# A change to a kernel

A Trainium2 kernel in raw Bass. Each change is traced through the code before it is run; then its result is given, and at the end why.

## The inputs

From the reference program:

~~~python
D_MODEL = 1024
BATCH = 1
SEQ = 256
DEPTH = 2
N_EVEN = (DEPTH + 1) // 2
N_ODD = DEPTH // 2
D_PLE = 256
D_FF = 2816
EPS = 1e-6
N_NORMS = 5
NEG_BIG = -1e30
F_MIN = 1e-6
LB_MAX = 0.999
A_HEADS = 8
A_HEAD_DIM = 64
A_WIDTH = A_HEADS * A_HEAD_DIM
A_CHUNK = 128
B_HEADS = 4
B_KEY_DIM = 128
B_VAL_DIM = 128
B_KW = B_HEADS * B_KEY_DIM
B_VW = B_HEADS * B_VAL_DIM
B_CHUNK = 64
EVEN_IN = 2 * A_WIDTH + 2 * B_KW + 2 * B_VW
EVEN_OUT = A_WIDTH + B_VW
C_HEADS = 8
C_NOPE = 128
C_ROPE = 64
C_V = 128
C_QK = C_NOPE + C_ROPE
Q_LORA = 384
KV_LORA = 256
ODD_IN = Q_LORA + KV_LORA + C_ROPE
ATTN_BLOCK = 128
ROPE_THETA = 10000.0
ATTN_SCALE = C_QK ** -0.5
DEPTH_2 = 1
ATTN_HEADS = 6
ATTN_HEAD_DIM = 64
ATTN_WIDTH = ATTN_HEADS * ATTN_HEAD_DIM
MOBA_BLOCK = 256
MOBA_TOPK = 3
MOBA_QUERY_CHUNK = 64
SSD_HEADS = 6
SSD_HEAD_DIM = 64
SSD_WIDTH = SSD_HEADS * SSD_HEAD_DIM
SSD_GROUPS = 2
SSD_STATE = 128
SSD_CONV = 4
SSD_CHUNK = 128
XBC_WIDTH = SSD_WIDTH + 2 * SSD_GROUPS * SSD_STATE
def setup_inputs(seed=0):
    out = dict(first_inputs(seed))
    for name, value in second_inputs(seed + 1).items():
        if name != "x":
            out[name + "_2"] = value
    return out
def setup_inputs(seed=0):
    import zlib
    import numpy as np
    out = dict(_drawn_inputs(seed))
    spreads = {}
    factors = {'gmlp_v_norm': 8.0,
     'gmlp_b_s': 8.0,
     'hgrn_out_norm': 8.0,
     'mla_q_a_norm': 8.0,
     'mla_kv_a_norm': 8.0,
     'mla_q_norm': 8.0,
     'mla_k_norm': 8.0,
     'conv_b_2': 7.12,
     'd_skip_2': 23.657,
     'ssd_norm_2': 15.111,
     'norm_ffn_2': 2.918,
     'norm_mix_2': 3.086,
     'dt_bias_2': 2.812,
     'a_log_2': 3.428,
     'pool_scale_2': 8.0}
    for name, (base, spread) in spreads.items():
        noise = np.random.default_rng([zlib.crc32(name.encode()), seed]).standard_normal(out[name].shape)
        drawn = base * np.exp(spread * noise) if base else spread * noise
        out[name] = __import__('jax').numpy.asarray(drawn.astype(out[name].dtype))
    for name, factor in factors.items():
        out[name] = (out[name] * factor).astype(out[name].dtype)
    return out
~~~

## The kernel

This version passes the check below. Parts that the changes do not touch are left out, as marked.

~~~python
import math
from contextlib import ExitStack
import concourse.bass as bass
from concourse import mybir
class Steps:
    def __init__(self, sem, names, calls=1):
        self.sem, self.names, self.calls, self.said = sem, names, calls, 0
    def after(self, name, call=0):
        return call * len(self.names) + self.names.index(name) + 1
    def done(self, instruction, name, call=0):
        self.said += 1
        assert self.said == self.after(name, call), (name, self.names[(self.said - 1) % len(self.names)])
        instruction.then_inc(self.sem, 1)
def build_block(nc, io, out):
    f32, f32r, i32 = mybir.dt.float32, mybir.dt.float32r, mybir.dt.int32
    ALU, ACT, AX = mybir.AluOpType, mybir.ActivationFunctionType, mybir.AxisListType
    P = 128
    T, D = io["x"].shape[1:]
    TT = T // P
    KT = D // P
    FF = io["ffn_w_gate"].shape[3]
    HC = 256
    NCH = FF // HC
    EPS = 1e-6
    assert T == 256 and D == 1024 and FF % HC == 0
    SLOT = 2048
    RING = 3
# ... lines 28 to 37 left out
    for name in PLAN:
        call_base.append([])
        bank_base.append([])
        for c, n in enumerate(FEATURES_OF[name]):
# ... lines 42 to 46 left out
    ROWS_A = 115
    CONVW, CONVB, ROWS_B = 0, 28, 35
    with ExitStack() as stack:
        def sb(name, shape, dt=f32):
            return stack.enter_context(nc.sbuf_tensor(name, shape, dt))
        def sem(name):
            return stack.enter_context(nc.semaphore(name))
        SPARE = 10240
        raw = sb("raw", [P, RING, SLOT])
        wh = sb("wh", [P, RING, SLOT], f32r)
        wl = sb("wl", [P, RING, SLOT], f32r)
        x = sb("x_rows", [P, TT, D])
        xn = sb("xn", [P, TT, D])
        hth = sb("hth", [P, KT, T], f32r)
        htl = sb("htl", [P, KT, T], f32r)
        silu_g = sb("silu_g", [P, TT, HC])
        prod = sb("prod", [P, TT, HC])
        prod_h = sb("prod_h", [P, 2, T], f32r)
        prod_l = sb("prod_l", [P, 2, T], f32r)
        r_diag = silu_g[:, 0, :].rearrange("p (t n) -> p t n", t=TT)
        ident = sb("ident", [P, P])
        rows_a = sb("rows_a", [P, P])
        rows_b = sb("rows_b", [P, P])
        cols = sb("cols", [P, ROWS_A])
        conv_cols = sb("conv_cols", [P, ROWS_B])
        r_row = sb("r_row", [P, T])
        ones = sb("ones", [P, P])
        mean_sq = sb("mean_sq", [P, TT])
        rstd = sb("rstd", [P, TT])
        minus_half = sb("minus_half", [P, 16])
        p_high = sb("p_high", [P, 2, T], f32r)
        p_low = sb("p_low", [P, 2, T], f32r)
# ... lines 79 to 82 left out
        vnorm = sb("vnorm", [P, 512])
        onorm = sb("onorm", [P, 128])
        qk_norm = sb("qk_norm", [P, 2, 64])
        ssd_gain = sb("ssd_gain", [P, 384])
        pool_gain = sb("pool_gain", [P, 256])
        dt_bias = sb("dt_bias", [P, 6])
        a_log = sb("a_log", [P, 6])
        d_skip = sb("d_skip", [P, 6])
        inv_freq = sb("inv_freq", [P, 32])
        pos_i = sb("pos_i", [P, TT], i32)
        lb = sb("lb", [P, 3, 4])
        with ExitStack() as lower:
# ... lines 95 to 101 stand in the diff
        raw_loaded = [sem(f"raw_loaded{r}") for r in range(RING)]
        first_loaded = [sem(f"first_loaded{j}") for j in range(2)]
        first_high = sem("first_high")
        first_low = sem("first_low")
# ... lines 106 to 112 stand in the diff
        ident_ready = sem("ident_ready")
        consts_ready = sem("consts_ready")
        cols_turned = sem("cols_turned")
        cols_ready = sem("cols_ready")
        x_ready = sem("x_ready")
# ... lines 118 to 148 left out
        def load_slot(sp, n, pieces):
            if n >= RING:
                sp.wait_ge(split_ready, n - RING + 1)
            assert len(pieces) == 2
            for dst, src in pieces:
                sp.dma_start(dst, src).then_inc(raw_loaded[n % RING], 16)
        def raw_view(n, k, w):
            return raw[:, n % RING, 0:k * w].rearrange("p (k n) -> p k n", k=k)
        width = [SLOT] * total
        for s, name in enumerate(PLAN):
# ... lines 159 to 165 left out
                    width[base[s] + 4 + j] = 4 * 262
        spare = {base[s] + u: u for s in range(1, len(PLAN)) if PLAN[s - 1] == "ple" for u in range(2)}
        def high_of(n):
            return spare_h[:, spare[n], :] if n in spare else wh[:, n % RING, :]
        def low_of(n):
# ... lines 171 to 195 stand in the diff
              .then_inc(split_ready, 1)
        class Ahead:
            def __init__(self, split):
                self.split, self.n = split, 0
            def through(self, eng, n):
                while self.n <= min(n, total - 1):
                    self.split(eng, self.n)
                    self.n += 1
            def before(self, eng, n):
                self.through(eng, n + RING - 1)
        act_ahead, dve_ahead = Ahead(split_high), Ahead(split_low)
        def take_slot(pe, n):
            pe.wait_ge(split_ready, n + 1)
# ... lines 209 to 217 left out
        def high_by(pe, s, c, banks_n):
            pe.wait_ge(cols_high, bank_base[s][c] + banks_n)
        def by_rows(outs, k, n, kk, w, first, last, off=0, cols_n=None):
            c = cols_n or w
            a, b = wh[:, n % RING, kk * w + off:kk * w + off + c], wl[:, n % RING, kk * w + off:kk * w + off + c]
            for tt in range(TT):
                m = product(outs[tt], hth[:, k, tt * P:(tt + 1) * P], htl[:, k, tt * P:(tt + 1) * P], a, b, first, last)
            return m
        def by_columns(o, k, n, kk, w, off, first, last):
            c = kk * w + off
            a, b = high_of(n)[:, c:c + P], low_of(n)[:, c:c + P]
            nc.tensor.matmul(o, b, hth[:, k, :], start=first, stop=False)
            nc.tensor.matmul(o, a, hth[:, k, :], start=False, stop=False)
            return nc.tensor.matmul(o, a, htl[:, k, :], start=False, stop=last)
        def project_out(pe, s, c, n, by_halves=True, rest=None, order=(0, 1, 2, 3)):
            for j in range(4):
                take_slot(pe, n + j)
                turned_by(pe, s, c, j + 1)
# ... lines 236 to 238 left out
                for i, (kk, half, tt) in enumerate(pieces):
                    k, at = 2 * order[j] + kk, kk * D + half * 512
                    m = product(bank(4 + 2 * tt + half), hth[:, k, tt * P:(tt + 1) * P], htl[:, k, tt * P:(tt + 1) * P],
                                wh[:, (n + j) % RING, at:at + 512], wl[:, (n + j) % RING, at:at + 512], j + kk == 0, j + kk == 4)
# ... lines 243 to 247 left out
        def load_square(sp, n, w, order=(0, 1, 2, 3)):
            v = w.rearrange("(k p) n -> p k n", p=P)
            for s, b in enumerate(order):
# ... lines 251 to 257 left out
        def rows_product(pe, n, outs, first_of=None, halfway=None, after_k=None):
            for half in range(2):
                take_slot(pe, n + half)
                for kk in range(4):
                    if first_of is not None and kk % 2 == 0:
                        turned_by(pe, first_of, 0, 2 * half + kk // 2 + 1)
# ... lines 264 to 270 left out
        def columns_product(pe, n, outs, w, first_of=None, halfway=None):
            for half in range(2):
                take_slot(pe, n + half)
                for kk in range(4):
                    if first_of is not None and kk % 2 == 0:
                        turned_by(pe, first_of, 0, 2 * half + kk // 2 + 1)
                    for j, o in enumerate(outs):
# ... lines 278 to 281 left out
        def turn_bank(b, n_k, src, to):
            for k in range(2 * b, min(2 * b + 2, n_k)):
                for tt in range(TT):
                    at = (k % 2) * T + tt * P
                    m = nc.tensor.transpose(ps[:, to, at:at + P], src[:, tt, k * P:(k + 1) * P], ident[:, :])
# ... lines 287 to 293 stand in the diff
        def turn_act(act, s, c, n_k, gain=None, banks=(0, 1, 2, 3), dst=None, part=None, order=(0, 1, 2, 3)):
            dst = hth if dst is None else dst
            for i in range(*(part or (0, (n_k + 1) // 2))):
                b = order[i]
                act.wait_ge(turned, bank_base[s][c] + i + 1)
                for k in range(2 * b, min(2 * b + 2, n_k)):
                    o = (k % 2) * T
                    g = 1.0 if gain is None else cols[:, gain + k:gain + k + 1]
                    m = nc.scalar.activation(dst[:, k, :], ps[:, banks[b], o:o + T], ACT.Copy, scale=g)
                m.then_inc(cols_high, 1)
        def turn_dve(dve, s, c, n_k, gain=None, banks=(0, 1, 2, 3), dst=None, dst_h=None, part=None, order=(0, 1, 2, 3)):
            dst = htl if dst is None else dst
            dst_h = hth if dst_h is None else dst_h
            for i in range(*(part or (0, (n_k + 1) // 2))):
                b = order[i]
                dve.wait_ge(cols_high, bank_base[s][c] + i + 1)
                for k in range(2 * b, min(2 * b + 2, n_k)):
                    o = (k % 2) * T
                    g = 1.0 if gain is None else cols[:, gain + k:gain + k + 1]
                    m = nc.vector.scalar_tensor_tensor(out=dst[:, k, :], in0=ps[:, banks[b], o:o + T], scalar=g,
                                                       in1=dst_h[:, k, :].bitcast(f32), op0=ALU.mult, op1=ALU.subtract)
                m.then_inc(cols_low, 1)
# ... lines 316 to 321 left out
        def turn_tile(pe, s, tt, u):
            pe.wait_ge(x_ready, 4 * (s - 1) + 2 * tt + u + 1)
            for k in range(4 * u, 4 * u + 4):
                m = nc.tensor.transpose(tile_turned(tt, u, k), x[:, tt, k * P:(k + 1) * P], ident[:, :])
            m.then_inc(turned, 1)
        def tile_act(act, s, tt, u, gain):
            act.wait_ge(turned, bank_base[s][0] + 2 * tt + u + 1)
            for k in range(4 * u, 4 * u + 4):
                m = nc.scalar.activation(hth[:, k, tt * P:(tt + 1) * P], tile_turned(tt, u, k), ACT.Copy,
                                         scale=cols[:, gain + k:gain + k + 1])
# ... lines 332 to 334 left out
        def tile_dve(dve, s, tt, u, gain):
            for k in range(4 * u, 4 * u + 4):
# ... lines 337 to 340 left out
                m = nc.vector.scalar_tensor_tensor(out=htl[:, k, tt * P:(tt + 1) * P], in0=tile_turned(tt, u, k),
                                                   scalar=cols[:, gain + k:gain + k + 1], in1=hth[:, k, tt * P:(tt + 1) * P].bitcast(f32),
                                                   op0=ALU.mult, op1=ALU.subtract)
# ... lines 344 to 346 left out
        def tile_by(pe, s, tt, k):
            if k == 0:
                pe.wait_ge(pair_low, TT * ples[s - 1] + tt + 1)
            if k in (2, 4):
                turned_by(pe, s, 0, 2 * tt + k // 4 + 1)
        def tile_high_by(pe, s, tt, k):
            if k == 0:
                pe.wait_ge(pair_high, TT * ples[s - 1] + tt + 1)
            else:
                high_by(pe, s, 0, 2 * tt + k // 4 + 1)
        def turned_by(pe, s, c, banks_n):
            pe.wait_ge(cols_low, bank_base[s][c] + banks_n)
        def half_tile(pe, s, tt, u):
            pe.wait_ge(x_ready, 4 * (s - 1) + 2 * tt + u + 1)
            for k in range(4 * u, 4 * u + 4):
                m = nc.tensor.transpose(ps[:, 2 * tt + u, (k % 4) * P:(k % 4 + 1) * P], x[:, tt, k * P:(k + 1) * P], ident[:, :])
            m.then_inc(turned, 1)
        def half_tile_act(act, s, tt, u, gain):
            act.wait_ge(turned, bank_base[s][0] + 2 * tt + u + 1)
            for k in range(4 * u, 4 * u + 4):
                m = nc.scalar.activation(hth[:, k, tt * P:(tt + 1) * P], ps[:, 2 * tt + u, (k % 4) * P:(k % 4 + 1) * P], ACT.Copy,
                                         scale=cols[:, gain + k:gain + k + 1])
# ... lines 369 to 371 left out
        def half_tile_dve(dve, s, tt, u, gain):
# ... lines 373 to 376 left out
            for k in range(4 * u, 4 * u + 4):
                m = nc.vector.scalar_tensor_tensor(out=htl[:, k, tt * P:(tt + 1) * P], in0=ps[:, 2 * tt + u, (k % 4) * P:(k % 4 + 1) * P],
                                                   scalar=cols[:, gain + k:gain + k + 1], in1=hth[:, k, tt * P:(tt + 1) * P].bitcast(f32),
                                                   op0=ALU.mult, op1=ALU.subtract)
            m.then_inc(cols_low, 1)
# ... lines 382 to 391 stand in the diff
                act_ahead.through(act, base[s] + 1)
            elif gain is not None:
                turn_act(act, s, 0, KT, gain, banks, part=(0, 2))
# ... lines 395 to 401 stand in the diff
                nc.scalar.activation(xn[:, tt, :], x[:, tt, :], ACT.Square, scale=1 / math.sqrt(D),
                                     accum_out=mean_sq[:, tt:tt + 1]).then_inc(sq_ready, 1)
        def norm_tiles_act(act, s, gain):
            for u in range(2):
                tile_act(act, s, 1, u, gain)
# ... lines 407 to 415 left out
            return 0 < s < len(PLAN) and PLAN[s] == "ffn" and PLAN[s - 1] != "ple"
        def turn_ahead(pe, s):
            if turned_ahead(s):
                for b in range(2):
                    turn_x(pe, s, b, FFN_BANKS[b])
# ... lines 421 to 430 stand in the diff
                dve_ahead.through(dve, base[s] + 1)
                for u in range(2):
                    half_tile_dve(dve, s, 1, u, gain)
            else:
                if not turned_ahead(s):
                    turn_dve(dve, s, 0, KT, gain, banks, part=(0, 2))
                dve_ahead.through(dve, base[s] + 1)
                turn_dve(dve, s, 0, KT, gain, banks, part=(2, 4))
        def rms(eng, s):
            eng.wait_ge(rstd_ready, TT * (s + 1))
        def rms_diagonals(dve, s, r):
            rms(dve, s)
            for tt in range(TT):
                m = nc.vector.tensor_scalar(r_diag[:, tt, :], ident[:, :], rstd[:, tt:tt + 1], None, ALU.mult)
# ... lines 445 to 454 left out
        def add_result(dve, s, scale):
            following = base[s] + SLOTS_OF[PLAN[s]]
            dve_ahead.through(dve, following)
            for half in range(2):
                if half == 0:
                    dve.wait_ge(half_ready, len([p for p in PLAN[:s] if p != "ple"]) + 1)
                else:
                    dve.wait_ge(weights_used, base[s] + SLOTS_OF[PLAN[s]])
                for tt in range(TT):
                    a = x[:, tt, half * 512:(half + 1) * 512]
                    nc.vector.scalar_tensor_tensor(out=a, in0=bank(4 + 2 * tt + half), scalar=scale, in1=a,
# ... lines 466 to 471 stand in the diff
            d = w_down.rearrange("(k p) n -> p k n", p=P)
            def gate_up(slot, half, c0):
                v = raw_view(slot, 4, 2 * HC)
                return [(v[:, :, 0:HC], g[:, 4 * half:4 * half + 4, bass.ds(c0, HC)]),
                        (v[:, :, HC:2 * HC], u[:, 4 * half:4 * half + 4, bass.ds(c0, HC)])]
            def down(slot, k0):
                v = raw_view(slot, 2, D)
                return [(v[:, j:j + 1, :], d[:, bass.ds(k0 + j, 1), :]) for j in range(2)]
            for j in range(2):
                if n == 0:
# ... lines 482 to 487 stand in the diff
                sp.wait_ge(raw_loaded[0], 32)
            with sp.Fori(0, NCH - 1) as i:
                for j in range(3):
                    sp.wait_ge(split_ready, i * 3 + (n + 2 + j - RING + 1))
                    pieces = gate_up(n + 2 + j, j, i * HC + HC) if j < 2 else down(n + 4, i * 2)
                    for dst, src in pieces:
                        sp.dma_start(dst, src).then_inc(raw_loaded[(n + 2 + j) % RING], 16)
# ... lines 495 to 497 left out
        def ffn_pe(pe, n, s, f):
            def gate_up(place, k, b=0):
                m = by_rows([bank(b), bank(b + 1)], k, place, k % 4, 2 * HC, k == 0, k == KT - 1)
                if k % 4 == 3:
                    m.then_inc(weights_used, 1)
            def down(place, first, last, halfway=None):
# ... lines 504 to 507 left out
                for i, (kk, tt, half) in enumerate(pieces):
                    at = kk * D + half * 512
                    m = product(bank(4 + 2 * tt + half), h[:, tt, kk * P:(kk + 1) * P], l[:, tt, kk * P:(kk + 1) * P],
                                wh[:, place % RING, at:at + 512], wl[:, place % RING, at:at + 512],
# ... lines 512 to 519 left out
            def turn_product(b=2):
                for tt in range(TT):
                    for kk in range(2):
                        at = tt * HC + kk * P
                        m = nc.tensor.transpose(ps[:, b, at:at + P], prod[:, tt, kk * P:(kk + 1) * P], ident[:, :])
                m.then_inc(prod_turned, 1)
            def turn_other_rows():
                pe.wait_ge(rows_loaded, 16 * ROWS_DMAS)
                nc.tensor.transpose(ps[:, 5, 0:ROWS_A], rows_a[0:ROWS_A, :], ident[0:ROWS_A, 0:ROWS_A])
                nc.tensor.transpose(ps[:, 5, P:P + ROWS_B], rows_b[0:ROWS_B, :], ident[0:ROWS_B, 0:ROWS_B]).then_inc(cols_turned, 1)
            def first_by_features(pe):
                if not turned_ahead(s):
# ... lines 532 to 557 stand in the diff
                    elif b in (0, 2) or s == 0:
                        take_slot(pe, n + b // 2)
# ... lines 560 to 568 stand in the diff
                    for u in range(2):
                        take_slot(pe, n + u)
                        w = [slice(kk * 2 * HC, (kk + 1) * 2 * HC) for kk in range(4)]
                        for group in (((0, 1), (2, 3)) if u == 0 else ((4, 5, 6, 7),)):
                            tile_high_by(pe, s, tt, group[0])
                            for k in group:
                                product_high(bank(tt), hth[:, k, t], high_of(n + u)[:, w[k % 4]], low_of(n + u)[:, w[k % 4]], k == 0)
                            tile_by(pe, s, tt, group[0])
                            for k in group:
                                m = product_low(bank(tt), htl[:, k, t], high_of(n + u)[:, w[k % 4]], k == KT - 1)
# ... lines 579 to 583 left out
            def chunk(c, first):
                for half in range(2):
                    pe.wait_ge(split_ready, c * 3 + (n + half))
# ... lines 587 to 589 left out
                pe.wait_ge(split_ready, c * 3 + (n + 2))
# ... lines 591 to 596 left out
            for half in range(2):
                take_slot(pe, n + 2 + half)
# ... lines 599 to 604 left out
            take_slot(pe, n + 4)
# ... lines 606 to 618 left out
            for half in range(2):
                take_slot(pe, n + 3 * c - 1 + half)
# ... lines 621 to 623 left out
            take_slot(pe, n + 3 * c + 1)
            down(n + 3 * c + 1, False, False, turn_last)
            pe.wait_ge(prod_low, (f + 1) * NCH)
            take_slot(pe, n + FFN_SLOTS - 1)
            down(n + FFN_SLOTS - 1, False, True)
        def ffn_act(act, n, s, f):
            def silu(used, b=0):
                act.wait_ge(weights_used, used)
                for tt in range(TT):
                    nc.scalar.activation(silu_g[:, tt, :], ps[:, b + tt, 0:HC], ACT.Silu, scale=rstd[:, tt:tt + 1]).then_inc(silu_ready, 1)
# ... lines 634 to 640 left out
            def high(c):
                act.wait_ge(blocks_moved, c * 16 + f * (NCH - 2) * 16)
                nc.scalar.activation(prod_tiles(prod_h), moved_tiles, ACT.Copy).then_inc(prod_high, 1)
            def high_turned(i, b, to):
                act.wait_ge(prod_turned, 2 * f + i)
                nc.scalar.activation(to[:, :, :], bank(b).rearrange("p (t k) -> p t k", t=TT), ACT.Copy)\
                  .then_inc(prod_high, 1)
            def split(c, j):
                r = (n + j) % RING
                act.wait_ge(raw_loaded[r], c * 32 + 32 * ((n + j) // RING + 1))
                act.wait_ge(weights_used, c * 3 + (n + j - RING + 1))
                nc.scalar.activation(wh[:, r, :], raw[:, r, :], ACT.Copy).then_inc(high_ready, 1)
# ... lines 653 to 659 left out
            if s == 0:
                act.wait_ge(cols_turned, 2)
                nc.scalar.activation(cols[:, MIX2:ROWS_A], ps[:, 5, MIX2:ROWS_A], ACT.Copy).then_inc(cols_ready, 1)
                nc.scalar.activation(conv_cols[:, :], ps[:, 5, P:P + ROWS_B], ACT.Copy).then_inc(cols_ready, 1)
# ... lines 664 to 689 left out
            if s + 1 in ple_of:
                turn_act(act, s + 1, 0, 2, dst=p_high, banks=(3,))
            act_ahead.before(act, n + FFN_SLOTS - 1)
        def ffn_dve(dve, n, s, f):
            def multiply(c, b=0):
                for tt in range(TT):
                    dve.wait_ge(silu_ready, c * TT + (f * NCH * TT + tt + 1))
                    m = nc.vector.scalar_tensor_tensor(out=prod[:, tt, :], in0=ps[:, b + tt, HC:2 * HC], scalar=rstd[:, tt:tt + 1],
# ... lines 698 to 703 left out
            def low(c):
                dve.wait_ge(prod_high, c + (f * NCH + 1))
                nc.vector.tensor_tensor(prod_tiles(prod_l), moved_tiles, prod_tiles(prod_h).bitcast(f32),
                                        ALU.subtract).then_inc(prod_low, 1)
            def low_turned(c, b, to, high):
                dve.wait_ge(prod_high, c + (f * NCH + 1))
                nc.vector.tensor_tensor(to[:, :, :], bank(b).rearrange("p (t k) -> p t k", t=TT),
                                        high[:, :, :].bitcast(f32), ALU.subtract).then_inc(prod_low, 1)
            def split(c, j):
                r = (n + j) % RING
                dve.wait_ge(high_ready, c * 3 + (n + j + 1))
                nc.vector.tensor_tensor(wl[:, r, :], raw[:, r, :], wh[:, r, :].bitcast(f32), ALU.subtract)\
                  .then_inc(split_ready, 1)
# ... lines 717 to 722 left out
            if s == 0:
                dve.wait_ge(cols_ready, 3)
                nc.vector.tensor_tensor(lb[:, 0, :], cols[:, LB:LB + 4], cols[:, LB:LB + 4], ALU.subtract).then_inc(lb_steps, 1)
            multiply(0)
            if s == 0:
# ... lines 728 to 730 left out
                dve_link(dve, nc.vector.tensor_tensor(lb[:, 0, :], lb[:, 2, :], lb[:, 2, :], ALU.subtract))
# ... lines 732 to 753 left out
            if s + 1 in ple_of:
                turn_dve(dve, s + 1, 0, 2, dst=p_low, dst_h=p_high, banks=(3,))
# ... lines 756 to 760 left out
        last_h, last_l = hth[:, KT - 2:KT, :], htl[:, KT - 2:KT, :]
# ... lines 762 to 768 left out
        final_sq = arena[:, 1024:1024 + TT * D].rearrange("p (t n) -> p t n", t=TT)
        last_sq = arena[:, 4096:4097]
# ... lines 771 to 777 left out
        p_rows = arena[:, 0:TT * HC].rearrange("p (t n) -> p t n", t=TT)
        ple_sq = arena[:, 1024:1024 + TT * D].rearrange("p (t n) -> p t n", t=TT)
        gained = arena[:, 5120:5120 + TT * D].rearrange("p (t n) -> p t n", t=TT)
        ple_ms = arena[:, 4096:4096 + 2 * TT]
        ple_warm = arena[:, 4104:4105]
        ple_rs = arena[:, 4100:4100 + TT]
        gain_row = arena[:, 8192:8192 + D]
# ... lines 785 to 795 left out
        def ple_pe(pe, s, l):
# ... lines 797 to 799 left out
            turned_by(pe, s, 0, 1)
            take_slot(pe, n)
            for tt in range(TT):
                for kk in range(2):
                    for half in range(2):
                        c = kk * D + half * 512
                        m = product(bank(2 * tt + half), p_high[:, kk, tt * P:(tt + 1) * P], p_low[:, kk, tt * P:(tt + 1) * P],
                                    wh[:, n % RING, c:c + 512], wl[:, n % RING, c:c + 512], kk == 0, kk == 1)
# ... lines 808 to 811 left out
            turned_by(pe, s, 1, 4)
            def gate_piece(j, kk, half, tt):
                k, at, r = 2 * j + kk, kk * D + half * 512, (n + 1 + j) % RING
                return product(bank(4 + 2 * tt + half), hth[:, k, tt * P:(tt + 1) * P], htl[:, k, tt * P:(tt + 1) * P],
                               wh[:, r, at:at + 512], wl[:, r, at:at + 512], k == 0, k == KT - 1)
            for j in range(2):
                take_slot(pe, n + 1 + j)
# ... lines 819 to 823 left out
            for tt in range(TT):
                for j in (2, 3):
                    take_slot(pe, n + 1 + j)
# ... lines 827 to 829 left out
                    for i, (kk, half) in enumerate(pieces):
# ... lines 831 to 839 left out
            else:
# ... lines 841 to 843 left out
                for _ in range(30):
                    nc.tensor.transpose(ps[:, 4, 0:P], ident[:, :], ident[:, :])
        def ple_act(act, s, l):
            n = base[s]
            turn_act(act, s, 1, KT, GAINS + (5 * l + 3) * KT, PLE_BANKS)
# ... lines 849 to 854 left out
            def part(tt, half):
                return xn[:, tt, half * 512:(half + 1) * 512]
            def sigmoid(tt, half):
# ... lines 858 to 861 left out
                ple_gate.done(nc.scalar.activation(part(tt, half), bank(4 + 2 * tt + half), ACT.Sigmoid, scale=rstd[:, tt:tt + 1]),
                              f"sigmoid{tt}{half}", l)
            def squares(tt, half):
                act.wait_ge(ple_vector.sem, ple_vector.after(f"product{tt}{half}", l))
                at = 2 * tt + half
                ple_gate.done(nc.scalar.activation(ple_sq[:, tt, half * 512:(half + 1) * 512], part(tt, half), ACT.Square,
# ... lines 868 to 896 left out
        def ple_dve(dve, s, l):
            n = base[s]
            turn_dve(dve, s, 1, KT, GAINS + (5 * l + 3) * KT, PLE_BANKS, part=(0, 2))
            dve_ahead.through(dve, n + 1)
            turn_dve(dve, s, 1, KT, GAINS + (5 * l + 3) * KT, PLE_BANKS, part=(2, 4))
# ... lines 902 to 906 left out
            def gain(tt):
                for half in range(2):
                    o = slice(half * 512, (half + 1) * 512)
                    dve.wait_ge(ple_vector.sem, ple_vector.after(f"product{tt}{half}", l))
                    ple_vector.done(nc.vector.tensor_tensor(gained[:, tt, o], xn[:, tt, o], gain_row[:, o], ALU.mult), f"gained{tt}{half}", l)
            def add(tt):
                dve.wait_ge(ple_rstd.sem, ple_rstd.after(f"rstd{tt}", l))
                dve.wait_ge(ple_vector.sem, ple_vector.after(f"gained{tt}1", l))
                for half in range(2):
                    o = slice(half * 512, (half + 1) * 512)
# ... lines 917 to 921 left out
            gain(0)
# ... lines 923 to 927 left out
            gain(1)
# ... lines 929 to 931 left out
        class Arena:
            def __init__(self):
                self.at = 0
            def __call__(self, n, pattern=None, **sizes):
                v = arena[:, self.at:self.at + n]
                self.at += n
                assert self.at <= arena.shape[1], self.at
                return v.rearrange(pattern, **sizes) if pattern else v
        def repeated(v, axis, n):
            v = v.unsqueeze(axis)
            return v.broadcast_to([n if i == axis else d for i, d in enumerate(v.shape)])
# ... lines 943 to 959 left out
        e_z = [ar(H * T, "p (h t) -> p h t", h=H) for _ in LEVELS]
# ... lines 961 to 1712 left out
        def mla_dve(dve, s):
# ... lines 1714 to 1729 left out
            rest, part = 2 * math.pi, 6.28125
            for _ in range(3):
                dve_link(dve, nc.vector.scalar_tensor_tensor(out=m_ang, in0=m_n, scalar=-part, in1=m_ang, op0=ALU.mult, op1=ALU.add))
                rest -= part
                part = math.ldexp(round(math.ldexp(rest, 20)), -20) if _ == 0 else rest
# ... lines 1735 to 1921 left out
        def hybrid_pe(pe, s):
# ... lines 1923 to 2033 left out
            def out_piece(k, half, tts=range(TT)):
                at, r = (k % 2) * D + half * 512, OUT_PLACE[k] % RING
                for tt in tts:
                    c = column.get(k, k)
                    m = product(bank(4 + 2 * tt + half), hth[:, c, tt * P:(tt + 1) * P], htl[:, c, tt * P:(tt + 1) * P],
                                wh[:, r, at:at + 512], wl[:, r, at:at + 512], k == 6, k == 3)
# ... lines 2040 to 2046 left out
            def attn_turn(h):
                pe.wait_ge(HA_ACT.sem, HA_ACT.after(f"probs{h}"))
                for j in range(3):
                    m = nc.tensor.transpose(ps[:, 2, j * P:(j + 1) * P], h_probs[h % 2][:, j * P:(j + 1) * P], ident[:, :])
# ... lines 2051 to 2064 left out
            def attn_rows(j):
                pe.wait_ge(HA_DVE.sem, HA_DVE.after(f"rows{2 * j + 1}"))
                for tt in range(TT):
                    at = T + tt * P
                    m = nc.tensor.transpose(ps[:, 3, at:at + P], xn[:, tt, j * P:(j + 1) * P], ident[:, :])
                HA_PE.done(m, f"rows_turned{j}")
            take_slot(pe, n + 12)
# ... lines 2072 to 2091 left out
            take_slot(pe, n + 13)
# ... lines 2093 to 2107 left out
            take_slot(pe, n + 14)
# ... lines 2109 to 2113 left out
            take_slot(pe, n + 15)
            r = OUT_PLACE[2] % RING
            places = [(column[k], tt, slice((k % 2) * D, (k % 2) * D + 512)) for k in (2, 3) for tt in range(TT)]
            for c, tt, w in places:
                product_high(bank(4 + 2 * tt), hth[:, c, tt * P:(tt + 1) * P], wh[:, r, w], wl[:, r, w], False)
            pe.wait_ge(HA_DVE.sem, HA_DVE.after("rest_low"))
            for c, tt, w in places:
                m = product_low(bank(4 + 2 * tt), htl[:, c, tt * P:(tt + 1) * P], wh[:, r, w], c == column[3])
# ... lines 2122 to 2125 left out
        def hybrid_act(act, s):
# ... lines 2127 to 2132 left out
            for tt in range(TT):
                m = nc.scalar.activation(h_prow[:, tt, :], ps[:, 4 + tt, SH:SH + HC], ACT.Copy, scale=rstd[:, tt:tt + 1])
# ... lines 2135 to 2142 left out
            HY_ACT.done(scaled_rows(h_u[:, :, 1024:1536], 0, ACT.Copy), "u2")
# ... lines 2144 to 2146 left out
            nc.scalar.activation(h_xs, ps[:, 2:4, 0:3 * P], ACT.Copy)
            HY_ACT.done(nc.scalar.activation(h_b, ps[:, 2:4, 3 * P:4 * P], ACT.Copy), "xs_rows")
# ... lines 2149 to 2152 left out
            HY_ACT.done(scaled_rows(h_u[:, :, 0:512], 4, ACT.Copy), "u0")
# ... lines 2154 to 2159 left out
            HY_ACT.done(nc.scalar.activation(h_qkt[:, 0:4, :], ps[:, 0:2, :], ACT.Copy), "qk_cols")
            act.wait_ge(weights_used, n + 12)
            HY_ACT.done(scaled_rows(h_u[:, :, 512:1024], 6, ACT.Copy), "u1")
            act.wait_ge(HY_PE.sem, HY_PE.after("pool_turned"))
            HY_ACT.done(nc.scalar.activation(hth[:, 6:8, :].rearrange("p k t -> p (k t)"), bank(3), ACT.Copy), "pool_high")
            act.wait_ge(HY_PE.sem, HY_PE.after("k_turned"))
            HY_ACT.done(nc.scalar.activation(h_qkt[:, 4:6, :].rearrange("p k t -> p (k t)"), bank(2), ACT.Copy), "k_cols")
# ... lines 2167 to 2173 left out
            def columns(h):
                act.wait_ge(HA_PE.sem, HA_PE.after(f"turned{h}"))
                HA_ACT.done(nc.scalar.activation(h_probs_t[h % 2], bank(2, 3 * P), ACT.Copy), f"columns{h}")
            def row_high(j):
                act.wait_ge(HA_PE.sem, HA_PE.after(f"rows_turned{j}"))
                HA_ACT.done(nc.scalar.activation(hth[:, j, :], ps[:, 3, T:2 * T], ACT.Copy), f"row_high{j}")
# ... lines 2180 to 2189 left out
            HA_ACT.done(nc.scalar.activation(hth[:, 2:4, :].rearrange("p k t -> p (k t)"), bank(0), ACT.Copy), "ssd_high")
            act.wait_ge(HA_PE.sem, HA_PE.after("rest_turned"))
            HA_ACT.done(nc.scalar.activation(hth[:, 4:6, :].rearrange("p k t -> p (k t)"), bank(1), ACT.Copy), "rest_high")
            act_ahead.before(act, n + 15)
        def hybrid_pool(pool, s):
# ... lines 2195 to 2208 left out
            for g, w in enumerate((2, 4, 8, 16)):
# ... lines 2210 to 2219 left out
        def hybrid_dve(dve, s):
# ... lines 2221 to 2225 left out
            def convolve(ks):
                done = {}
                for j in range(CONV):
                    for k in ks:
# ... lines 2230 to 2266 left out
            for g in range(4):
                dst, w = h_sum[g % 2], 2 ** g
                dve_link(dve, nc.vector.tensor_tensor(dst[:, :, PADP:PADP + T], src[:, :, PADP:PADP + T], src[:, :, PADP - w:PADP - w + T], ALU.add))
                rows = slice(64 * (g % 2), 64 * (g % 2) + 64)
                d = h_diff[rows, g // 2, :]
                dve_link(dve, nc.vector.tensor_tensor(d, dst[rows, g // 2, PADP:PADP + T], h_count[rows, g // 2, :], ALU.mult))
                m = nc.vector.tensor_tensor(d, d, h_p[rows, g // 2, PADP:PADP + T], ALU.subtract)
# ... lines 2274 to 2303 left out
            dve_link(dve, nc.vector.tensor_tensor(h_decay, acb, repeated(h_acum, 2, P), ALU.subtract))
# ... lines 2305 to 2319 left out
            def low(k, n_k, src):
                return nc.vector.tensor_tensor(htl[:, k:k + n_k, :].rearrange("p k t -> p (k t)"), src,
                                               hth[:, k:k + n_k, :].bitcast(f32).rearrange("p k t -> p (k t)"), ALU.subtract)
# ... lines 2323 to 2391 left out
        PARAM_ROWS = [(rows_a, GAINS, io["norm_gains"].rearrange("l n (k p) -> (l n k) p", p=P)),
# ... lines 2393 to 2402 left out
        def load_rows(q, which):
            for dst, at, v in which:
                q.dma_start(dst[at:at + v.shape[0], :], v).then_inc(gains_rows_loaded if v is PARAM_ROWS[0][2] else rows_loaded, 16)
# ... lines 2406 to 2413 left out
        ROWS_DMAS, PARAM_DMAS = len(PARAM_ROWS) - 1, 10
        HD = D // 2
        def final_dve(dve):
# ... lines 2417 to 2429 left out
            normed(0, slice(0, D), "rstd0")
            normed(1, slice(0, HD), "rstd1")
            normed(1, slice(HD, D), "rstd1")
        def final_act(act):
            for tt, o, at, name in ((0, slice(0, D), mean_sq[:, 0:1], "0"), (1, slice(0, HD), mean_sq[:, 1:2], "1a"),
                                    (1, slice(HD, D), last_sq, "1b")):
# ... lines 2436 to 2442 left out
                pool_link(pool, nc.gpsimd.tensor_scalar(v, v, EPS, None, ALU.add))
                if tt == 1:
                    pool.wait_ge(FIN_ACT.sem, FIN_ACT.after("square1b"))
                    pool_link(pool, nc.gpsimd.tensor_tensor(v, v, last_sq, ALU.add))
                FIN_POOL.done(nc.gpsimd.tensor_tensor(rstd[:, tt:tt + 1], v, minus_half[:, 0:1], ALU.pow), f"rstd{tt}")
# ... lines 2448 to 2455 stand in the diff
                    even_load(sp, s)
                if name == "mla":
                    mla_load(sp, s)
                if name == "hybrid":
                    hybrid_load(sp, s)
# ... lines 2461 to 2469 left out
            for i, (tt, o) in enumerate(((0, slice(0, D)), (1, slice(0, HD)), (1, slice(HD, D)))):
# ... lines 2471 to 2474 left out
        def _(pool):
            pool_link(pool, nc.gpsimd.memset(ident[:, :], 0.0))
            nc.gpsimd.affine_select(out=ident[:, :], in_=ident[:, :], compare_op=ALU.not_equal, fill=1.0, base=0,
                                    pattern=[[-1, P]], channel_multiplier=1).then_inc(ident_ready, 1)
            pool_link(pool, nc.gpsimd.memset(minus_half[:, :], -0.5))
            for j in range(32):
# ... lines 2481 to 2486 stand in the diff
                    load_repeated(pool)
                if name == "even":
                    even_pool(pool, s)
                if name == "mla":
                    mla_pool(pool, s)
                if name == "hybrid":
                    hybrid_pool(pool, s)
                if name == "ple":
                    ple_pool(pool, s, ples[s])
# ... lines 2496 to 2502 stand in the diff
            for s, name in enumerate(PLAN):
                if name == "even":
                    even_act(act, s)
                if name == "mla":
                    mla_act(act, s)
# ... lines 2508 to 2519 left out
        def _(dve):
            dve.wait_ge(cols_ready, 1)
            dve.wait_ge(consts_ready, 2)
            for s, name in enumerate(PLAN):
# ... lines 2524 to 2532 left out
                    ple_dve(dve, s, ples[s])
                if name == "ffn":
                    ffn_dve(dve, base[s], s, fs[s])
            final_dve(dve)
# ... lines 2537 to 2543 stand in the diff
            for s, name in enumerate(PLAN):
                if name == "even":
                    even_pe(pe, s)
                if name == "mla":
# ... lines 2548 to 2559 left out
def kernel(**inputs):
# ... lines 2561 to 2564 left out
    arrays, io = {}, {}
    for name in INPUTS:
        a = np.ascontiguousarray(inputs[name])
        arrays["in_" + name] = a
        io[name] = nc.dram_tensor("in_" + name, a.shape, mybir.dt.from_np(a.dtype), kind="ExternalInput").ap()
# ... lines 2570 to 2573 left out
~~~

## The check

Each version is built for the chip and then run in the instruction-level simulator with its race detector on. The run must end, and the outputs must be finite and agree with the reference within bounds. A version can fail by a data race, a semaphore race, a deadlock, NaN or inf, wrong values, a read of memory that it has not written, or a refusal by the build. The simulator fills memory that was never written with NaN and refuses most reads of bytes that still belong to an earlier tile.

## Change 1, to the kernel above

~~~diff
--- before.py
+++ after.py
@@ -95,7 +95,8 @@
             lower.enter_context(nc.sbuf_tensor("below_spare", [P, SPARE], f32))
             spare_h = lower.enter_context(nc.sbuf_tensor("spare_h", [P, 2, SLOT], f32r))
             spare_l = lower.enter_context(nc.sbuf_tensor("spare_l", [P, 2, SLOT], f32r))
-        arena = sb("arena", [P, 20552])
+        arena = sb("arena", [P, 20544])
+        first_table = sb("first_table", [P, 1])[:, :]
         ps = stack.enter_context(nc.psum_tensor("ps", [P, 8, 512], f32))
         def bank(b, w=512):
             return ps[:, b, 0:w]
@@ -106,7 +107,7 @@
         high_ready = sem("high_ready")
         split_ready = sem("split_ready")
         weights_used = sem("weights_used")
-        x_loaded = sem("x_loaded")
+        x_loaded = [sem(f"x_loaded{half}") for half in range(2)]
         params_loaded = sem("params_loaded")
         gains_rows_loaded = sem("gains_rows_loaded")
         rows_loaded = sem("rows_loaded")
@@ -171,25 +172,22 @@
             return spare_l[:, spare[n], :] if n in spare else wl[:, n % RING, :]
         def first_part(t, n, j):
             return t[:, n, j * SLOT // 2:(j + 1) * SLOT // 2]
+        def split_high_part(act, n, j):
+            loaded, done = ((first_loaded[n], first_high), (raw_loaded[n], high_ready))[j]
+            act.wait_ge(loaded, 32)
+            nc.scalar.activation(first_part(wh, n, j), first_part(raw, n, j), ACT.Copy).then_inc(done, 1)
+        def split_low_part(dve, n, j):
+            ready, done = ((first_high, first_low), (high_ready, split_ready))[j]
+            dve.wait_ge(ready, n + 1)
+            nc.vector.tensor_tensor(first_part(wl, n, j), first_part(raw, n, j), first_part(wh, n, j).bitcast(f32),
+                                    ALU.subtract).then_inc(done, 1)
         def split_high(act, n):
-            if n < 2:
-                act.wait_ge(first_loaded[n], 32)
-                nc.scalar.activation(first_part(wh, n, 0), first_part(raw, n, 0), ACT.Copy).then_inc(first_high, 1)
-                act.wait_ge(raw_loaded[n], 32)
-                nc.scalar.activation(first_part(wh, n, 1), first_part(raw, n, 1), ACT.Copy).then_inc(high_ready, 1)
-                return
             act.wait_ge(raw_loaded[n % RING], 32 * (n // RING + 1))
             if n >= RING and n not in spare:
                 act.wait_ge(weights_used, n - RING + 1)
             nc.scalar.activation(high_of(n)[:, 0:width[n]], raw[:, n % RING, 0:width[n]], ACT.Copy)\
               .then_inc(high_ready, 1)
         def split_low(dve, n):
-            if n < 2:
-                for j, (ready, done) in enumerate(((first_high, first_low), (high_ready, split_ready))):
-                    dve.wait_ge(ready, n + 1)
-                    nc.vector.tensor_tensor(first_part(wl, n, j), first_part(raw, n, j), first_part(wh, n, j).bitcast(f32),
-                                            ALU.subtract).then_inc(done, 1)
-                return
             dve.wait_ge(high_ready, n + 1)
             nc.vector.tensor_tensor(low_of(n)[:, 0:width[n]], raw[:, n % RING, 0:width[n]],
                                     high_of(n)[:, 0:width[n]].bitcast(f32), ALU.subtract)\
@@ -287,7 +285,7 @@
             m.then_inc(turned, 1)
         def turn_x(pe, s, b, to):
             if s == 0:
-                pe.wait_ge(x_loaded, 16 * TT)
+                pe.wait_ge(x_loaded[b // 2], 16 * TT)
             else:
                 pe.wait_ge(x_ready, 4 * (s - 1) + (3 + b // 2 if PLAN[s - 1] == "ple" else 2 * (b // 2 + 1)))
             turn_bank(b, KT, x, to)
@@ -382,10 +380,14 @@
         def norm_act(act, s, gain, banks=(0, 1, 2, 3)):
             if s == 0:
                 turn_act(act, s, 0, KT, gain, banks, part=(0, 1))
-                act_ahead.through(act, 0)
-                turn_act(act, s, 0, KT, gain, banks, part=(1, 3))
-                act_ahead.through(act, 1)
+                split_high_part(act, 0, 0)
+                turn_act(act, s, 0, KT, gain, banks, part=(1, 2))
+                split_high_part(act, 0, 1)
+                turn_act(act, s, 0, KT, gain, banks, part=(2, 3))
+                split_high_part(act, 1, 0)
                 turn_act(act, s, 0, KT, gain, banks, part=(3, 4))
+                split_high_part(act, 1, 1)
+                act_ahead.n = 2
             elif PLAN[s] == "hybrid":
                 for u in range(2):
                     half_tile_act(act, s, 1, u, gain)
@@ -395,7 +397,8 @@
                 act_ahead.through(act, base[s] + 1)
                 turn_act(act, s, 0, KT, gain, banks, part=(2, 4))
             if s == 0:
-                act.wait_ge(x_loaded, 16 * TT)
+                act.wait_ge(x_loaded[0], 16 * TT)
+                act.wait_ge(x_loaded[1], 16 * TT)
             else:
                 act.wait_ge(x_ready, 4 * s)
             for tt in range(TT):
@@ -421,10 +424,14 @@
         def norm_dve(dve, s, gain, banks=(0, 1, 2, 3)):
             if s == 0:
                 turn_dve(dve, s, 0, KT, gain, banks, part=(0, 1))
-                dve_ahead.through(dve, 0)
-                turn_dve(dve, s, 0, KT, gain, banks, part=(1, 3))
-                dve_ahead.through(dve, 1)
+                split_low_part(dve, 0, 0)
+                turn_dve(dve, s, 0, KT, gain, banks, part=(1, 2))
+                split_low_part(dve, 0, 1)
+                turn_dve(dve, s, 0, KT, gain, banks, part=(2, 3))
+                split_low_part(dve, 1, 0)
                 turn_dve(dve, s, 0, KT, gain, banks, part=(3, 4))
+                split_low_part(dve, 1, 1)
+                dve_ahead.n = 2
             elif PLAN[s] == "hybrid":
                 for u in range(2):
                     half_tile_dve(dve, s, 0, u, gain)
@@ -466,6 +473,10 @@
                                                    op0=ALU.mult, op1=ALU.add).then_inc(x_ready, 1)
                 if half == 0 and turned_ahead(s + 1):
                     turn_dve(dve, s + 1, 0, KT, FFN_GAIN[fs[s + 1]], FFN_BANKS, part=(0, 2))
+        def load_x(sp, half):
+            for tt in range(TT):
+                o = slice(half * 512, half * 512 + 512)
+                sp.dma_start(x[:, tt, o], io["x"][0, tt * P:(tt + 1) * P, o]).then_inc(x_loaded[half], 16)
         def ffn_load(sp, n, w_gate, w_up, w_down):
             g = w_gate.rearrange("(k p) n -> p k n", p=P)
             u = w_up.rearrange("(k p) n -> p k n", p=P)
@@ -482,6 +493,8 @@
                     for i, (part, loaded) in enumerate(((slice(0, 2), first_loaded[j]), (slice(2, 4), raw_loaded[j]))):
                         for dst, src in gate_up(j, j, 0):
                             sp.dma_start(dst[:, part, :], src[:, part, :]).then_inc(loaded, 16)
+                    if j == 0:
+                        load_x(sp, 1)
                 else:
                     load_slot(sp, n + j, gate_up(n + j, j, 0))
             if n == 0:
@@ -532,26 +545,33 @@
                     turn_x(pe, s, 0, FFN_BANKS[0])
                     turn_x(pe, s, 1, FFN_BANKS[1])
                 if s == 0:
+                    for b in range(2):
+                        w = [slice(kk * 2 * HC, (kk + 1) * 2 * HC) for kk in (2 * b, 2 * b + 1)]
+                        ks = (2 * b, 2 * b + 1)
+                        high_by(pe, s, 0, b + 1)
+                        if b == 0:
+                            pe.wait_ge(first_high, 1)
+                        else:
+                            pe.wait_ge(high_ready, 1)
+                        for k in ks:
+                            for tt in range(TT):
+                                nc.tensor.matmul(bank(tt), hth[:, k, tt * P:(tt + 1) * P], wh[:, 0, w[k % 2]], start=k == 0, stop=False)
+                        turned_by(pe, s, 0, b + 1)
+                        for k in ks:
+                            for tt in range(TT):
+                                nc.tensor.matmul(bank(tt), htl[:, k, tt * P:(tt + 1) * P], wh[:, 0, w[k % 2]], start=False, stop=False)
+                        if b == 0:
+                            pe.wait_ge(first_low, 1)
+                        else:
+                            take_slot(pe, 0)
+                        for k in ks:
+                            for tt in range(TT):
+                                m = nc.tensor.matmul(bank(tt), hth[:, k, tt * P:(tt + 1) * P], wl[:, 0, w[k % 2]], start=False, stop=False)
+                    m.then_inc(weights_used, 1)
                     turn_x(pe, s, 2, FFN_BANKS[2])
                     turn_x(pe, s, 3, FFN_BANKS[3])
-                if s == 0:
-                    high_by(pe, s, 0, 1)
-                    pe.wait_ge(first_high, 1)
-                    w = [slice(kk * 2 * HC, (kk + 1) * 2 * HC) for kk in range(2)]
-                    for k in range(2):
-                        for tt in range(TT):
-                            nc.tensor.matmul(bank(tt), hth[:, k, tt * P:(tt + 1) * P], wh[:, 0, w[k]], start=k == 0, stop=False)
-                    turned_by(pe, s, 0, 1)
-                    for k in range(2):
-                        for tt in range(TT):
-                            nc.tensor.matmul(bank(tt), htl[:, k, tt * P:(tt + 1) * P], wh[:, 0, w[k]], start=False, stop=False)
-                    pe.wait_ge(first_low, 1)
-                    for k in range(2):
-                        for tt in range(TT):
-                            nc.tensor.matmul(bank(tt), hth[:, k, tt * P:(tt + 1) * P], wl[:, 0, w[k]], start=False, stop=False)
-                    turn_other_rows()
                 for b in range(4):
-                    if s == 0 and b == 0:
+                    if s == 0 and b < 2:
                         continue
                     if s == 0 and b == 2:
                         pe.wait_ge(first_low, b // 2 + 1)
@@ -560,9 +580,11 @@
                     turned_by(pe, s, 0, b + 1)
                     for k in (2 * b, 2 * b + 1):
                         gate_up(n + b // 2, k)
-                    if b == 0 and s > 0:
+                    if b == 0:
                         turn_x(pe, s, 2, FFN_BANKS[2])
                         turn_x(pe, s, 3, FFN_BANKS[3])
+                if s == 0:
+                    turn_other_rows()
             def first_by_tiles(pe):
                 for tt in range(TT):
                     t = slice(tt * P, (tt + 1) * P)
@@ -2448,8 +2470,7 @@
         block = stack.enter_context(nc.Block())
         @block.sync
         def _(sp):
-            for tt in range(TT):
-                sp.dma_start(x[:, tt, :], io["x"][0, tt * P:(tt + 1) * P, :]).then_inc(x_loaded, 16)
+            load_x(sp, 0)
             for s, name in enumerate(PLAN):
                 n, f = base[s], fs[s]
                 if name == "even":
@@ -2481,6 +2502,7 @@
                 m = nc.gpsimd.memset(inv_freq[:, j:j + 1], 10000.0 ** (-2 * j / 64))
             m.then_inc(consts_ready, 1)
             nc.gpsimd.memset(ones[:, :], 1.0).then_inc(consts_ready, 1)
+            load_rows(pool, PARAM_ROWS[1:])
             for s, name in enumerate(PLAN):
                 norm_pool(pool, s)
                 if s == 0:
@@ -2496,7 +2518,9 @@
             final_pool(pool)
         @block.scalar
         def _(act):
-            load_rows(act, PARAM_ROWS)
+            load_rows(act, PARAM_ROWS[:1])
+            act.wait_ge(ident_ready, 1)
+            nc.scalar.activation(first_table, ident[:, 0:1], ACT.Copy)
             act.wait_ge(cols_turned, 1)
             nc.scalar.activation(cols[:, 0:MIX2], ps[:, 7, 0:MIX2], ACT.Copy).then_inc(cols_ready, 1)
             act.wait_ge(cols_ready, 1)
@@ -2537,7 +2561,7 @@
         @block.tensor
         def _(pe):
             pe.wait_ge(ident_ready, 1)
-            for _ in range(24):
+            for _ in range(16):
                 nc.tensor.transpose(ps[:, 7, 0:P], ident[:, :], ident[:, :])
             pe.wait_ge(gains_rows_loaded, 16)
             nc.tensor.transpose(ps[:, 7, 0:MIX2], rows_a[0:MIX2, :], ident[0:MIX2, 0:MIX2]).then_inc(cols_turned, 1)
~~~

### Trace

1. Hunks in diff order.
 - `arena` goes from 20552 to 20544 columns; a new `first_table` [P,1] follows it.
 - `x_loaded` becomes two semaphores.
 - `split_high`/`split_low` lose their `n < 2` branches; `split_high_part`/`split_low_part` carry them (slots 0 and 1 of `raw`, `wh`, `wl`).
 - `turn_x` at s == 0 waits on `x_loaded[b // 2]`.
 - `norm_act`/`norm_dve` at s == 0 alternate turned banks with half-slot splits and set `n = 2`; the squares wait for both halves.
 - `load_x` is new; `ffn_load` issues half 1 after slot 0.
 - `first_by_features` does banks 0 and 1 by hand, then turns 2 and 3; `turn_other_rows` moves to the end.
 - The sync engine loads half 0 first; pool issues `PARAM_ROWS[1:]`; the scalar engine issues `[:1]` and writes `first_table`; warm-up transposes drop from 24 to 16.

2. x halves. `load_x(sp, half)` issues TT = 2 DMAs of [128, 512], each +16 on `x_loaded[half]`, so 32 is reached only when both have landed. `turn_x` waits `16 * TT` = 32. Bank b reads features k = 2b, 2b+1: b = 0, 1 read columns 0..511 (half 0); b = 2, 3 read 512..1023 (half 1). Each index matches its bytes. Half 1 is issued only under `if n == 0`, j == 0; the s == 0 branches name `FFN_BANKS` and `first_loaded`, and slot numbers start at 0, so the first part is an ffn with n = 0. The Trainium skill (DMA page) warns about two DMAs sharing a semaphore when a partial count is waited on; here only the full 32 is waited on, by `pe` and by `act`.

3. Other readers of `x` at s = 0. The ACT squares wait on both semaphores. `add_result` on DVE reads and writes x after `half_ready` from PE, and PE reached that point after `x_loaded[1]` in `turn_x` b = 2. Ordering against the DMAs is therefore inherited.

4. Half-slot splits, by value. ACT runs turn 0, `split_high_part(0,0)` (`first_loaded[0]` 32, `first_high` → 1), turn 1, part (0,1) (`raw_loaded[0]` 32, `high_ready` → 1), turn 2, part (1,0) (`first_high` → 2), turn 3, part (1,1) (`high_ready` → 2). DVE waits `ready, n + 1`: first_high 1, high_ready 1, first_high 2, high_ready 2, producing first_low 1, split_ready 1, first_low 2, split_ready 2. These are the totals of the removed branches. `first_part` covers columns 0..1023 and 1024..2047, kk 0,1 and kk 2,3 of width 512. `act_ahead.n = 2` and `dve_ahead.n = 2` equal what two `through` calls had left, so no slot is split twice or skipped.

5. Does the new PE order close a cycle? PE turns banks 0 and 1 (turned 1, 2), then waits cols_high 1, first_high 1, cols_low 1, first_low 1; then cols_high 2, high_ready 1, cols_low 2, split_ready 1. Those come from ACT turns 0, 1 and splits (0,0), (0,1), and from the matching DVE items. ACT asks for turned 3 only after (0,1), and DVE asks for cols_high 3 only after its own (0,1). So PE gets all its counts before either engine needs bank 2. PE then turns 2 and 3; ACT turn 2 proceeds, part (1,0) needs a DMA only, turn 3 has turned 4. At b = 2 PE waits first_low 2; at b = 3 `take_slot(pe, n + b // 2)` waits split_ready 2. No wait depends on a later one.

6. Arithmetic of the hand-written part. For b = 0, `w` holds kk 0,1 and k is 0,1; for b = 1 it holds kk 2,3 and `w[k % 2]` maps 2 to kk 2 and 3 to kk 3. Each k receives high·high, low·high and high·low, the three terms of `by_columns`. `start=k == 0` fires once per bank tt (banks 0 and 1, so neither clears the other's bits). Later terms accumulate, and `gate_up(n + 1, k)` for k = 4..7 continues with first False and last at k = 7.

7. `weights_used`. In the loop, `gate_up` increments at k % 4 == 3. Its k = 3 call is gone for s == 0, and `m.then_inc(weights_used, 1)` replaces it on the last slot-0 matmul. Slot 1 adds one at k = 7. The total is two as before; PE matmuls finish in program order, so the slot is free when the count says so.

8. Can turning banks 2 and 3 mid-accumulation hit banks 0 or 1? For s > 0 the same `turn_x` calls already follow `gate_up` into banks 0 and 1 at b == 0, with the same `FFN_BANKS`, so that tuple must avoid both for the passing version's sums to survive. The `b == 0` condition without `s > 0` is reached only for s > 0, because s == 0 skips b < 2.

9. `turn_other_rows` writes bank 5 and raises `cols_turned` to 2. ACT needs it in `ffn_act`, after `norm_act`, which does not depend on it. DVE waits `cols_ready` 3 before `multiply(0)`. The next accumulation into banks 4..7 is `down`, which needs the product from `multiply`, hence ACT's reads of bank 5 are over. By the move all four turned banks have been read (`turned_by` 4), so overlap with `FFN_BANKS` is less possible than before.

10. Row loads. `load_rows` chooses the semaphore by `v is PARAM_ROWS[0][2]`, and slicing keeps the tuple objects. Scalar gives gains_rows_loaded 16; pool gives `len(PARAM_ROWS) - 1` increments of 16, matching `ROWS_DMAS`. Each destination has a single writer. Pool issues them before `norm_pool`, so nothing blocks them; plain copies from that queue are legal.

11. `first_table`. ACT reads `ident[:, 0:1]` after `ident_ready` 1, which sits on the affine_select. Output is SBUF f32 and never read. Its semaphore wait has no clear.

12. Space. Old arena: 20552 × 4 = 82208 bytes. New: 20544 × 4 = 82176, freeing 32. The table needs 4 bytes, or 32 if padded so. The printed tensors add to about 210632 bytes of about 212,800 with lines 79 to 82 unseen; growth is not positive under a 32-byte pad. `spare_l` ends at 10240 + 4096 + 4096 = 18432 columns, inside 20544. Does any layout need the dropped eight columns? `Arena` asserts `self.at <= arena.shape[1]`; its allocations are mostly left out, and printed fixed views end at 9216. This stays open.

13. Bank 7 warm-up: 16 rather than 24 transposes into unread columns; the gains transpose still waits `gains_rows_loaded` 16 and ACT reads after `cols_turned` 1.

14. Weighing. No printed line leads to a fault. The riskiest new access is PE reading slot 0's second half early; `pe.wait_ge(high_ready, 1)` and `take_slot(pe, 0)` close it. Residual risk lies in the unseen arena layouts and any unseen use of `x_loaded`. The forecast is that the version will pass.

Verdict before the run: it passes the check (chance of passing: 85 in 100).

### Result

The version passed the check.

## Why change 1 passed

A near version failed with a semaphore race:

~~~text
SemaphoreRace: PE (I-3342) waits for semaphore $110 x_loaded >= 32, which can be met by SP (I-52) (incremented it to 16), SP (I-53) (incremented it to 32) and also by SP (I-58) (incremented it to 48), SP (I-59) (incremented it to 64): on hardware the wait may pass after either.
~~~

From that version to this one:

~~~diff
--- before.py
+++ after.py
@@ -96,5 +96,6 @@
             spare_h = lower.enter_context(nc.sbuf_tensor("spare_h", [P, 2, SLOT], f32r))
             spare_l = lower.enter_context(nc.sbuf_tensor("spare_l", [P, 2, SLOT], f32r))
-        arena = sb("arena", [P, 20552])
+        arena = sb("arena", [P, 20544])
+        first_table = sb("first_table", [P, 1])[:, :]
         ps = stack.enter_context(nc.psum_tensor("ps", [P, 8, 512], f32))
         def bank(b, w=512):
@@ -107,5 +108,5 @@
         split_ready = sem("split_ready")
         weights_used = sem("weights_used")
-        x_loaded = sem("x_loaded")
+        x_loaded = [sem(f"x_loaded{half}") for half in range(2)]
         params_loaded = sem("params_loaded")
         gains_rows_loaded = sem("gains_rows_loaded")
@@ -285,5 +286,5 @@
         def turn_x(pe, s, b, to):
             if s == 0:
-                pe.wait_ge(x_loaded, 16 * TT * (b // 2 + 1))
+                pe.wait_ge(x_loaded[b // 2], 16 * TT)
             else:
                 pe.wait_ge(x_ready, 4 * (s - 1) + (3 + b // 2 if PLAN[s - 1] == "ple" else 2 * (b // 2 + 1)))
@@ -397,5 +398,6 @@
                 turn_act(act, s, 0, KT, gain, banks, part=(2, 4))
             if s == 0:
-                act.wait_ge(x_loaded, 32 * TT)
+                act.wait_ge(x_loaded[0], 16 * TT)
+                act.wait_ge(x_loaded[1], 16 * TT)
             else:
                 act.wait_ge(x_ready, 4 * s)
@@ -475,5 +477,5 @@
             for tt in range(TT):
                 o = slice(half * 512, half * 512 + 512)
-                sp.dma_start(x[:, tt, o], io["x"][0, tt * P:(tt + 1) * P, o]).then_inc(x_loaded, 16)
+                sp.dma_start(x[:, tt, o], io["x"][0, tt * P:(tt + 1) * P, o]).then_inc(x_loaded[half], 16)
         def ffn_load(sp, n, w_gate, w_up, w_down):
             g = w_gate.rearrange("(k p) n -> p k n", p=P)
@@ -2519,5 +2521,5 @@
             load_rows(act, PARAM_ROWS[:1])
             act.wait_ge(ident_ready, 1)
-            nc.scalar.activation(cols[:, 0:1], ident[:, 0:1], ACT.Copy)
+            nc.scalar.activation(first_table, ident[:, 0:1], ACT.Copy)
             act.wait_ge(cols_turned, 1)
             nc.scalar.activation(cols[:, 0:MIX2], ps[:, 7, 0:MIX2], ACT.Copy).then_inc(cols_ready, 1)
~~~

The riskiest place is the early read of half of `x`. PE transposes banks 0 and 1 (columns 0 to 511) while the DMAs for columns 512 to 1023 may be in flight. `then_inc(x_loaded[half], 16)` with `pe.wait_ge(x_loaded[b // 2], 16 * TT)` keeps it right: each semaphore receives only two DMAs, 2 × 16 = 32, so 32 cannot be reached without both DMAs of that half.

The near version put all four DMAs on one `x_loaded`, and `turn_x` waited `16 * TT * (b // 2 + 1)`, which is 32 for b = 0 and 1. The message names that wait, PE I-3342. It lists SP I-52 and I-53 as the increments to 16 and 32, and I-58 and I-59 as able to meet the wait too. The last two are likely the half-1 loads issued by `load_x(sp, 1)`. Waits for 64, as in the near ACT line `32 * TT`, need all four DMAs and are not named.

The rule stands in the message, and the Trainium skill's DMA page agrees: a wait can pass on a later DMA's early engine completions, so each in-flight buffer that is waited for by itself needs its own semaphore. The kernel before change 1 was protected because its waits, on PE in `turn_x` and on ACT, were both for `16 * TT`, which covered both of its DMAs.

On a chip. No chip run of this version is shown, and a pass in the simulator leaves that open.

The trace in hindsight. Step 2 decided it: two DMAs per semaphore, both needed for 32, and `b // 2` matching the columns read. This is the rule the near version broke.

Step 13 is false in "transposes into unread columns": the warm-up writes `ps[:, 7, 0:P]`, and ACT later reads `ps[:, 7, 0:MIX2]` of those columns, after the gains transpose has overwritten them.

Step 12's sum recounts to 210632 with the old arena. Its padding is a guess, and lines 79 to 82 are left out. Steps 8 and 9 rest partly on the unprinted `FFN_BANKS` and the left-out lines of `down`; step 3 rests on the unprinted increments of `half_ready`. The pass settles the open arena doubt and the doubt about an unseen use of `x_loaded`, as far as the build and simulator go.

To carry over. When a load is split so that a consumer starts on its first part, check whether any DMA outside that part increments the semaphore waited on; if one does, and its increment is ordered neither after the wait nor after the increments that the wait counts, a partial count proves nothing about which data landed.
